# A change to a kernel

A Trainium2 kernel in Tile. Each change is traced through the code before it is run; then its result is given, and at the end why.

## The inputs

From the reference program:

~~~python
D_MODEL = 2048
BATCH = 1
SEQ = 512
DEPTH = 2
D_MIX = D_MODEL
HEAD_DIM = 128
N_HEADS_A = 8
N_HEADS_B = 8
D_A = N_HEADS_A * HEAD_DIM
D_B = N_HEADS_B * HEAD_DIM
IDX_HEADS = 16
IDX_DIM = 64
TOPK_MAX = 256
Q_BLOCK = 128
RET_CHUNK = 128
N_BUCKETS = 32
MAX_EXACT = 16
MAX_DISTANCE = 128
ROPE_BASE = 10000.0
EPS = 1e-6
IN_SIZES = (D_A, HEAD_DIM, HEAD_DIM, D_A, IDX_HEADS * IDX_DIM, IDX_DIM, IDX_HEADS, D_B, D_B, D_B, D_B)
N_IN = 2 * D_A + 2 * HEAD_DIM + IDX_HEADS * IDX_DIM + IDX_DIM + IDX_HEADS + 4 * D_B
kernel_name = "hymba_dsa_retnet_hybrid"
_drawn_inputs = setup_inputs
def setup_inputs(seed: int = 0) -> dict:
    key = jax.random.key(seed)
    ks = jax.random.split(key, 12)
    f32 = jnp.float32
    x = jax.random.normal(ks[0], (BATCH, SEQ, D_MODEL), f32)
    c = jax.random.normal(ks[1], (BATCH, D_MODEL), f32)
    positions = jnp.broadcast_to(jnp.arange(SEQ, dtype=jnp.int32)[None, :], (BATCH, SEQ))
    rel_bias = 0.5 * jax.random.normal(ks[2], (N_BUCKETS, N_HEADS_A), f32)
    norm_gain = 1.0 + 0.05 * jax.random.normal(ks[3], (DEPTH, D_MODEL), f32)
    w_mod = 0.5 * D_MODEL ** -0.5 * jax.random.normal(ks[4], (DEPTH, D_MODEL, 3 * D_MODEL), f32)
    b_mod = 0.02 * jax.random.normal(ks[5], (DEPTH, 3 * D_MODEL), f32)
    w_in = D_MODEL ** -0.5 * jax.random.normal(ks[6], (DEPTH, D_MODEL, N_IN), f32)
    q_norm_gain = 1.0 + 0.05 * jax.random.normal(ks[7], (DEPTH, HEAD_DIM), f32)
    k_norm_gain = 1.0 + 0.05 * jax.random.normal(ks[8], (DEPTH, HEAD_DIM), f32)
    ret_norm_gain = 1.0 + 0.05 * jax.random.normal(ks[9], (DEPTH, D_B), f32)
    w_out = D_MIX ** -0.5 * jax.random.normal(ks[10], (DEPTH, D_MIX, D_MODEL), f32)
    return {"x": x, "c": c, "positions": positions, "rel_bias": rel_bias,
            "norm_gain": norm_gain, "w_mod": w_mod, "b_mod": b_mod, "w_in": w_in,
            "q_norm_gain": q_norm_gain, "k_norm_gain": k_norm_gain,
            "ret_norm_gain": ret_norm_gain, "w_out": w_out}
def setup_inputs(seed=0):
    import zlib
    import numpy as np
    out = dict(_drawn_inputs(seed))
    spreads = {}
    factors = {'rel_bias': 3.762,
     'norm_gain': 2.748,
     'b_mod': 2.718,
     'q_norm_gain': 8.0,
     'k_norm_gain': 8.0,
     'ret_norm_gain': 5.435}
    for name, (base, spread) in spreads.items():
        noise = np.random.default_rng([zlib.crc32(name.encode()), seed]).standard_normal(out[name].shape)
        drawn = base * np.exp(spread * noise) if base else spread * noise
        out[name] = __import__('jax').numpy.asarray(drawn.astype(out[name].dtype))
    for name, factor in factors.items():
        out[name] = (out[name] * factor).astype(out[name].dtype)
    return out
~~~

## The kernel

This version passes the check below. Parts that the changes do not touch are left out, as marked.

~~~python
import math
from collections import deque
from contextlib import ExitStack
import numpy as np
import concourse.bass as bass
import concourse.tile as tile
from concourse import mybir
from concourse._compat import with_exitstack
F32 = mybir.dt.float32
F32R = mybir.dt.float32r
BF = mybir.dt.bfloat16
I32 = mybir.dt.int32
AF = mybir.ActivationFunctionType
OP = mybir.AluOpType
PSUM = bass.MemoryType.PSUM
DRAM = bass.MemoryType.DRAM
AX = mybir.AxisListType
P = 128
T = 512
NB = T // P
D = 2048
KT = D // P
DEPTH = 2
HA = 8
HB = 8
N_IN = 7504
QA, KA, VA, GA, QI, KI, WI, QB, KB, VB, GB = (
    0, 1024, 1152, 1280, 2304, 3328, 3392, 3408, 4432, 5456, 6480)
EPS = 1e-6
NEG = -1e30
REPL = -3e38
TOPK = 128
TI = T - TOPK
GBUFS = 28
QC = 256
W12, W11, W22, S3, S1, S2, S4 = range(7)
SEVEN = [("P1", W11, "B11"), ("P6", S2, "T2"), ("P7", S3, "T3"), ("P5", S1, "T1"),
         ("P2", W12, "B21"), ("P4", W22, "T4"), ("P3", S4, "B22")]
BUD = 4.0
MWBUFS = 2
MODN = [{"QA": 0.5, "GA": 1.0, "GB": 1.5, "OUT": 1.65}, {"QK": 0.5, "GA": 1.0}]
DEBUG = False
PLAN = [("S", 0, 0), ("E", 0, 0, 2, 0), ("S", 0, 1), ("E", 0, 0, 2, 1), ("E", 1, 0, 2),
# ... lines 44 to 46 left out
NE = 8
EARLY = [max(it[3] for it in PLAN if it[0] == "E" and it[1] == i) for i in range(NE)]
FREE = (2, 3, 4)
RMOD = 4.0
RBIAS, KBIAS = 6.0, 3
REST = [(0, 2, k) for k in range(16)] + [(1, q, k) for k in range(16) for q in (0, 1)] + [(1, 2, k) for k in range(16)]
HVA = 2
M0AHEAD = 4
MX0 = 2
WA, WS, WL = 24, 4, 8
C_ID, C_C, C_CAUS, C_INV, C_THR, C_BLK, C_ONE, C_END = 0, 128, 144, 272, 273, 274, 278, 406
C_BM, C_NG, C_RG, C_QG, C_KG, C_RB, C_RS, C_TOP, C_ALL = 406, 502, 534, 550, 552, 554, 562, 570, 571
def shape_constants():
# ... lines 60 to 69 left out
    cst[:, C_THR] = -np.tile((np.array(thr, np.float64) - 0.5).astype(np.float32), 4)
# ... lines 71 to 80 left out
def laid_out(host):
    cst, dec = shape_constants()
    prm = np.zeros((P, C_ALL - C_END), np.float32)
    def put(c0, rows):
        prm[:, c0 - C_END:c0 - C_END + rows.shape[0]] = rows.T
# ... lines 86 to 92 left out
    put(C_RB, np.tile(rel, (4, 1)).T)
    put(C_RS, np.tile(np.concatenate([np.zeros_like(rel[:1]), rel[:31]]), (4, 1)).T)
    put(C_TOP, np.tile(rel[31], 16)[None])
# ... lines 96 to 101 left out
    def __init__(self, W, cols, kper, kind, nt, act, evac, pool="pj", pre=None, post=None, name="", kr=(0, KT), t0=0):
        self.W, self.cols, self.kper, self.kind, self.nt = W, cols, kper, kind, nt
        self.act, self.evac, self.pool, self.pre, self.post, self.name = act, evac, pool, pre, post, name
        self.N = sum(w for _, w in cols)
        self.k0, self.k1 = kr
        self.t0 = t0
        self.nch = (self.k1 - self.k0) // kper
        self.ps = None
        self.by_ch = {}
@with_exitstack
def hybrid_trunk(ctx, tc, xt, positions, wmod, w_in, w_out, cst_d, dec_d, out):
    nc = tc.nc
    arena = ctx.enter_context(tc.tile_pool(name="arena", bufs=1))
    ring = ctx.enter_context(tc.tile_pool(name="ring", bufs=3))
    gen = ctx.enter_context(tc.tile_pool(name="gen", bufs=GBUFS))
    small = ctx.enter_context(tc.tile_pool(name="small", bufs=1))
    psum = ctx.enter_context(tc.tile_pool(name="psum", bufs=4, space=PSUM))
    dram = ctx.enter_context(tc.tile_pool(name="dram", bufs=1, space=DRAM))
# ... lines 120 to 127 left out
    def G(name, dt=F32):
        return gen.tile([P, T], dt, name=name, tag="g")
    def gen_mw(name, dt=F32):
        return gen.tile([P, D], dt, name=name, tag="mw", bufs=MWBUFS)
    def MW():
        return gen_mw("mw")
    def PX(name):
        return psum.tile([P, T], F32, name=name, tag="px")
    def A(i, name, dt=F32):
        return arena.tile([P, T], dt, name=name, tag=f"A{i}")
    def sm(name, n, tag=None, bufs=1, dt=F32):
        return small.tile([P, n], dt, name=name, tag=tag or name, bufs=bufs)
    def f(a):
        return a.bitcast(F32)
    def transposed(o, i, idn):
        nc.tensor.transpose(o, i, idn)
    cst = sm("cst", C_ALL)
    posi = gen.tile([P, T], I32, name="posi", tag="g")
# ... lines 146 to 155 left out
    xs_d = [xt.rearrange("(k p) t -> k p t", p=P), dram.tile([KT, P, T], F32, name="xs1")]
    bias_d = dram.tile([NB, P, HA, T], F32, name="bias_d")
# ... lines 158 to 160 left out
    def bm(l, o, n):
        return cst[:, C_BM + 3 * KT * l + o:C_BM + 3 * KT * l + o + n]
    def ng(l, o, n):
        return cst[:, C_NG + KT * l + o:C_NG + KT * l + o + n]
    MD = [sm(f"md{l}", 3 * KT) for l in range(DEPTH)]
    MB = [sm(f"mb{l}", 3 * KT) for l in range(DEPTH)]
# ... lines 167 to 171 left out
    def mod_col(l, q, k):
        n = 2 * k + q if q < 2 else 2 * KT + k
        return MD[l][:, n:n + 1]
    tasks = deque()
    flags = set()
    def spawn(g):
        tasks.append(g)
    def fill(budget):
        spent = 0.0
        for g in list(tasks):
            if spent >= budget:
                break
            while True:
                r = next(g, None)
                if r is None:
# ... lines 187 to 189 left out
                spent += cost
                if not again or spent >= budget:
                    break
    def need(flag):
        n = 0
        while flag not in flags:
            n += 1
            assert n < 10000 and tasks, flag
            fill(1e9)
        if n:
            print("drained for", flag, n)
    stream = []
    wf, whl = {}, {}
    st = {"dma": 0, "hi": 0, "split": 0, "i": 0, "mod": 0.0}
    seven = {}
    def seven_load(t, g, ch):
        w, col = g.W, g.cols[0][0]
        row = 2 * ch * P * D + col
        for o, at, gap in ((0, QC, P * D - QC), (2 * QC, 0, P * D + QC)):
            dma(t[:, o:o + 2 * QC].rearrange("p (b c) -> p b c", c=QC),
                bass.AP(tensor=w.tensor, offset=w.offset + row + at, ap=[[D, P], [gap, 2], [1, QC]]))
    def seven_hi(i):
        if "sum" not in seven:
            seven["sum"] = sm("wsum", D, tag="cb")
        w, s = wf[i], seven["sum"][:, i % 2 * 1024:(i % 2 + 1) * 1024]
        h = ring.tile([P, 1024], F32R, name="wh", tag="wh")
# ... lines 216 to 225 left out
        for sh, _, c in pieces:
            act(sh, s[:, c], AF.Copy)
        whl[i] = h, s, pieces
    def seven_lo(i):
        h, s, pieces = whl[i]
        lo = ring.tile([P, 1024], F32R, name="wl", tag="wl")
# ... lines 232 to 234 left out
        def part(q):
            if q < 3:
                return h[:, q * QC:(q + 1) * QC], lo[:, q * QC:(q + 1) * QC]
            c0 = (q - 3) * QC
            sh, sl, c = next(p for p in pieces if p[2].start <= c0 < p[2].stop)
            o = c0 - c.start
            return sh[:, o:o + QC], sl[:, o:o + QC]
        whl[i] = h, lo, part
    def load_chunk(i):
        g, ch = stream[i]
        t = G("wf") if i in FREE else ring.tile([P, 1024], F32, name="wf", tag="wf")
# ... lines 246 to 255 left out
        wf[i] = t
    def split_hi(i):
        g, ch = stream[i]
        if g.kind == "7":
            seven_hi(i)
            return
        n = g.kper * g.N
        h = G("wh", F32R) if i in FREE else ring.tile([P, 1024], F32R, name="wh", tag="wh")
        act(h[:, :n], wf[i][:, :n], AF.Copy)
        whl[i] = h
    def split_lo(i):
        g, ch = stream[i]
        if g.kind == "7":
            seven_lo(i)
            return
        n = g.kper * g.N
        lo = G("wl", F32R) if i in FREE else ring.tile([P, 1024], F32R, name="wl", tag="wl")
        tt(lo[:, :n], wf.pop(i)[:, :n], f(whl[i][:, :n]), op=OP.subtract)
        whl[i] = (whl[i], lo)
    def ahead(nd, ns, nh=0):
        while st["dma"] < min(nd, len(stream)):
            load_chunk(st["dma"])
            st["dma"] += 1
        while st["hi"] < min(max(ns, nh), len(stream)):
            split_hi(st["hi"])
            st["hi"] += 1
            if st["split"] < ns:
                split_lo(st["split"])
                st["split"] += 1
        while st["split"] < min(ns, len(stream)):
            split_lo(st["split"])
            st["split"] += 1
    def step(budget=3.0, modn=2):
# ... lines 289 to 296 left out
        if whl:
            state["gate"] = f(whl[max(whl)][1][:, :1])
        while st["mod"] >= 1.0:
            st["mod"] -= 1.0
            next(modgen, None)
        if not last:
            fill(budget)
        g.by_ch.get(ch, chunk_mm)(i)
# ... lines 305 to 310 left out
    def chunk_mm(i, only=None, late=None):
        g, ch = stream[i]
        if g.ps is None:
            g.ps = [psum.tile([P, T], F32, name=f"pj{n}", tag=g.pool) for n in range(g.nt)]
        end = only is None or only == g.kper - 1
        last = end and ch == g.nch - 1
        wh, wl = whl.pop(i) if end else whl[i]
# ... lines 318 to 341 left out
    def mod_add(l, q, k, w, lo=0, hi=D):
        init = mpart["t"] if lo else 0.0
        a = mod_col(l, q, k)
        if hi < D:
            a = mpart["t"] = sm("mp", 1, bufs=4)
        if "gate" in state:
            nc.gpsimd.tensor_copy(a, state["gate"])
        nc.vector.tensor_tensor_reduce(w[:, lo:hi], w[:, lo:hi], cb[:, lo:hi], scale=ng(l, k, 1) if q == 1 else 1.0,
                                       scalar=init, op0=OP.mult, op1=OP.add, accum_out=a)
    def mod_end(l, a, n):
        tt(MD[l][:, a:a + n], MD[l][:, a:a + n], MB[l][:, a:a + n], op=OP.add)
# ... lines 353 to 356 left out
    def mod0_loads(lim=None):
        while m0["load"] < len(steps0):
            n = m0["load"]
            b, lo, hi = steps0[n]
            done = steps0[m0["add"]][0] if m0["add"] < len(steps0) else 2 * KT
            if lim is not None and n >= lim or b >= done + M0AHEAD:
                break
            if lo == 0:
                keys = [("mw", m0["mw"] % MWBUFS)] + [("HP", j) for j in range(b // 4 + 1, KT // 2)]
                free = [k for k in keys if k not in m0_last or m0_last[k] < done - (b < 2 * KT - 4)]
                if not free:
                    break
                k = min(free, key=lambda k: m0_last.get(k, -1))
                if k[0] == "mw":
                    m0["mw"] += 1
                    m0_tile[b] = MW()
                else:
                    m0_tile[b] = arena.tile([P, D], F32, name="mw0", tag=f"HP{k[1]}")
# ... lines 375 to 377 left out
    def mod0_add():
        n = m0["add"]
        mod0_loads(n + 1)
        b, lo, hi = steps0[n]
        mod_add(0, b % 2, b // 2, m0_tile[b], lo, hi)
        end = b % 2 == 1 and hi == D
        if end:
            mod_end(0, b - 1, 2)
        m0["add"] += 1
        mod0_loads()
        return b // 2, end, (hi - lo) / D
    def mod_rest():
        tiles = {}
        def load(j, lo):
            if j < len(REST):
                if lo == 0:
                    tiles[j] = MW()
                dma(tiles[j][:, lo:lo + D // 2], wmod[2 * KT + j][:, lo:lo + D // 2])
# ... lines 396 to 408 left out
    HP = {}
    def HLT(k, name):
        if k % 2 == 0:
            HP[k // 2] = arena.tile([P, 4 * T], F32R, name=name, tag=f"HP{k // 2}")
        o = 2 * T * (k % 2)
        t = HP[k // 2][:, o:o + 2 * T]
        return t[:, :T], t[:, T:]
    def make_h(l, k, xt, rstd, between=None):
        u = G("u")
        hh, hl = HLT(k, "h")
        for c, r in zip(HALF, rstd) if isinstance(rstd, list) else [(slice(0, T), rstd)]:
            stt(u[:, c], xt[:, c], mod_col(l, 1, k), r, op0=OP.mult, op1=OP.mult)
            act(hh[:, c], u[:, c], AF.Identity, bias=mod_col(l, 0, k))
        if between:
            between()
        for c in HALF if isinstance(rstd, list) else [slice(0, T)]:
            stt(hl[:, c], u[:, c], mod_col(l, 0, k), f(hh[:, c]), op0=OP.add, op1=OP.subtract)
        Hh[k], Hl[k] = hh, hl
    def put_y(k, yt):
        hh, hl = HLT(k, "y")
        act(hh, yt, AF.Copy)
        tt(hl, yt, f(hh), op=OP.subtract)
        Hh[k], Hl[k] = hh, hl
    YT = {}
    def put_seven(p, y0, y1):
        a, b = slice(0, QC), slice(QC, 2 * QC)
        hp = arena.tile([P, 4 * T], F32R, name="y", tag=f"HP{p}")
# ... lines 436 to 444 left out
        def put(keys, src, th, oh, tl, ol):
            n = src.shape[-1]
            hi, lo = th[:, oh:oh + n], tl[:, ol:ol + n]
            act(hi, src, AF.Copy)
            tt(lo, src, f(hi), op=OP.subtract)
            for j, key in enumerate(keys):
                c = slice(j * QC, (j + 1) * QC)
                names[key] = hi[:, c], lo[:, c]
# ... lines 453 to 457 left out
    def hact(k):
        return Hh[k], Hl[k]
    def add_sq(ssq, xt, k):
        if k == 0:
            act(ssq, xt, AF.Square)
        else:
            q = G("sq")
            act(q, xt, AF.Square)
            tt(ssq, ssq, q, op=OP.add)
    wz = sm("wz", P, dt=BF)
    nc.vector.memset(wz, 0.0)
    def warm(n, on=None):
        if n:
            ps = PX("pw")
            if on is not None:
                mm(ps[:, P:P + 1], ones, on, start=True, stop=True)
            for _ in range(n):
                mm(ps[:, :P], wz, wz, start=True, stop=True)
    HALF = (slice(0, T // 2), slice(T // 2, T))
    def rstd_col(pss, n, then=None, tag="px"):
        r = sm("rcol", NB)
        nc.vector.tensor_reduce(r, pss[:, :n].rearrange("p (k j) -> p j k", j=NB), axis=AX.X, op=OP.add)
        act(r, r, AF.Sqrt, bias=eps, scale=1.0 / D)
        if then:
            then()
        nc.vector.reciprocal(r, r)
        state["prb"] = []
        for c in HALF:
            pb = psum.tile([P, T], F32, name="prb", tag=tag)[:, c]
# ... lines 487 to 490 left out
    def copy_rstd():
        state["rstd"] = G("rstd")
        for c, pb in zip(HALF, state.pop("prb")):
            act(state["rstd"][:, c], pb, AF.Copy)
    X = {}
    state = {}
    def load_x(k):
        X[k] = A(k, "xT")
        dma(X[k], xs_d[0][k])
    def row_sums(ps, q, col):
        for j in range(NB):
            mm(ps[:, col + j:col + j + 1], q[:, j * P:(j + 1) * P], ones[:, :1], start=True, stop=True)
        return col + NB
    def bcast_c(i):
        ps = PX("pc")
        for j in range(4):
            n = 4 * i + j
            mm(ps[:, j * P:(j + 1) * P], cs[:, n:n + 1].to_broadcast([P, P]), ident, start=True, stop=True)
        return ps
    def make_xr(k):
        if "prb" in state:
            for c, pb in zip(HALF, state["prb"]):
                tt(X[k][:, c], X[k][:, c], pb, op=OP.mult)
        else:
            tt(X[k], X[k], state["rstd"], op=OP.mult)
        return X[k]
    def make_h0(k, xr):
        hv = G("hv") if k < HVA else xr
        hh, hl = HLT(k, "h")
        act(hh, xr, AF.Identity, bias=mod_col(0, 0, k), scale=mod_col(0, 1, k))
        if k < HVA:
            ts(hv, xr, mod_col(0, 1, k), mod_col(0, 0, k), op0=OP.mult, op1=OP.add)
        else:
            act(hv, xr, AF.Identity, bias=mod_col(0, 0, k), scale=mod_col(0, 1, k))
        yield
        tt(hl, hv, f(hh), op=OP.subtract)
        Hh[k], Hl[k] = hh, hl
        yield
    def start():
        rot, bias = rot_tables(), bias_tables()
        for k in range(KT):
            load_x(k)
        dma(posi, bass.AP(tensor=positions.tensor, offset=positions.offset, ap=[[0, P], [1, T]]))
        mod0_loads(4)
        ahead(2, 0)
        mod0_loads(8)
        ahead(5, 0)
        warm(WA)
        act(cs, cst[:, C_C:C_C + KT], AF.Silu)
        act(sm("dummy", 1), cs[:, :1], AF.Sqrt, bias=eps, scale=0.0)
        bias_parts()
        pc = [bcast_c(i) for i in range(4)]
        def put_c(i):
            v = cb[:, i * T:(i + 1) * T]
            if i % 2:
                nc.vector.tensor_copy(v, pc[i])
            else:
                act(v, pc[i], AF.Copy)
        put_c(1)
        put_c(3)
        ind, pend = {}, []
        def get_ind(u):
            ind[u] = indicators(*UNITS[u])
        def begin(u):
            pend.append(unit_mm(*UNITS[u], ind[u]))
        def flush(n=0):
            while len(pend) > n:
                unit_end(*pend.pop(0))
        pss = psum.tile([P, T], F32, name="prs", tag="pj")
        ssq, col = G("ssq"), 0
        for k in range(KT):
            q = G("sq") if k else ssq
            act(q, X[k], AF.Square)
            if k in (3, 5):
                put_c(k - 3)
            if k % 3 == 0 and 0 < k < KT - 1:
                col = row_sums(pss, q, col)
                warm(WS if k < 12 else WL)
            elif k:
                tt(ssq, ssq, q, op=OP.add)
        col = row_sums(pss, ssq, col)
        act(onesr, ones, AF.Copy)
        mod0_add()
        rstd_col(pss, col, None, "pj")
        mod0_add()
        pos_tables()
        get_ind(0)
        ahead(3, 0, 1)
        mod0_add()
        mod0_add()
        begin(0)
        make_h(0, 0, X[0], state["prb"], lambda: ahead(3, 1))
        copy_rstd()
        ahead(3, 2)
        get_ind(1)
        flush()
        st.update(have=0, t=RMOD, tb=0.0, done=0)
        hgen, xr = {}, {}
        def get_xr(k):
            if k < KT and k not in xr:
                xr[k] = make_xr(k)
        def mod_step():
            if m0["add"] < len(steps0):
                b, lo, hi = steps0[m0["add"]]
                if b % 2 and hi == D:
                    get_xr(b // 2)
                k, end, size = mod0_add()
            else:
                end, size = False, 1
            for j in list(hgen):
                next(hgen.pop(j))
                st["have"] = j + 1
            if end:
                hgen[k] = make_h0(k, xr.pop(k))
                next(hgen[k])
                if k == 1:
                    next(hgen.pop(k))
                    st["have"] = k + 1
            return size
        st["have"] = 1
        ahead(7, 2)
        late, after = [], None
        for i, only, kend, cost in WORK:
            while st["have"] < kend:
                if DEBUG:
                    print("forced", i, st["have"], kend)
                mod_step()
            if kend == 2 and len(ind) == NEU:
                flags.add("early")
                ahead(5, 4)
                for u in range(1, NEU):
                    begin(u)
                    flush(1)
                flush()
                ind.clear()
            end = only is None or only == stream[i][0].kper - 1
            ahead(max(st["done"] + 3, i + 1), max(st["done"] + 1, i + 1))
            chunk_mm(i, only, late)
            st["done"] += end
            ns = st["done"] + 1 if end else 0
            ahead(0, 0, st["done"] + 2 if end else 0)
            st["t"] += cost
            unit = False
            if st["have"] >= KBIAS:
                if "pos" not in flags:
                    flags.add("pos")
                    next(bias)
                    for l in range(DEPTH):
                        ts(gqk[l], cst[:, C_QG + l:C_QG + l + 1], cst[:, C_KG + l:C_KG + l + 1], P ** -0.5,
                           op0=OP.mult, op1=OP.mult)
                st["tb"] += cost
                unit = st["tb"] >= RBIAS
                st["tb"] -= RBIAS * unit
            if unit:
                next(bias)
            ahead(ns + 3, ns)
            while st["t"] >= RMOD:
                st["t"] -= RMOD * mod_step()
            for ev, n, ps in late:
                ev(n, ps)
            late.clear()
            while stores and st["have"] > 1:
                stores.popleft()()
            if unit:
                next(bias)
        X.clear()
        st["i"] = NS
        while stores:
            stores.popleft()()
        spawn(rot)
        spawn(bias)
    def pre_l1(ch):
        for k in (2 * ch + 4, 2 * ch + 5):
            if 6 <= k < KT:
                make_h(1, k, X[k], state["rstd"])
        if ch == 7:
            X.clear()
    hp = {}
    def make_hh(k, hf):
        c = HALF[hf]
        if not hf:
            hp[k] = G("u")
            Hh[k], Hl[k] = HLT(k, "h")
        u = hp[k] if not hf else hp.pop(k)
        stt(u[:, c], X[k][:, c], mod_col(1, 1, k), state["prb"][hf], op0=OP.mult, op1=OP.mult)
        act(Hh[k][:, c], u[:, c], AF.Identity, bias=mod_col(1, 0, k))
        stt(Hl[k][:, c], u[:, c], mod_col(1, 0, k), f(Hh[k][:, c]), op0=OP.add, op1=OP.subtract)
    def s_halves(i):
        g = stream[i][0]
        w = [whl.pop(i + d) for d in range(3)]
        g.ps = [psum.tile([P, T], F32, name=f"pj{n}", tag=g.pool) for n in range(g.nt)]
        for hf in range(2):
            for d in range(3):
                for k in (2 * d, 2 * d + 1):
                    if hf or d:
                        make_hh(k, hf)
                for n in (2 * hf, 2 * hf + 1):
                    for kk in range(2):
                        ah, al = hact(2 * d + kk)
                        q, tb, o = g.ps[n][:, :g.N], slice(n * P, (n + 1) * P), slice(kk * g.N, (kk + 1) * g.N)
                        mm(q, ah[:, tb], w[d][0][:, o], start=d + kk == 0, stop=False)
                        mm(q, ah[:, tb], w[d][1][:, o], start=False, stop=False)
                        mm(q, al[:, tb], w[d][0][:, o], start=False, stop=False)
        copy_rstd()
    tab = {}
    stores = deque()
    def rot_tables():
        pos = tab["pos"]
        ang, n, r = G("ang"), G("nn"), G("rr")
        ts(ang, pos, cst[:, C_INV:C_INV + 1], None, op0=OP.mult)
        magic = 12582912.0
        ts(n, ang, 1.0 / (2 * math.pi), magic, op0=OP.mult, op1=OP.add)
        ts(n, n, magic, None, op0=OP.subtract)
        c1 = 6.28125
        c2 = float(np.float32(2 * math.pi - c1))
        c2 = float(np.frombuffer((np.frombuffer(np.float32(c2).tobytes(), np.uint32) & np.uint32(0xFFFFF000)).tobytes(), np.float32)[0])
        c3 = 2 * math.pi - c1 - c2
        stt(r, n, -c1, ang, op0=OP.mult, op1=OP.add)
        yield 2.0, False
        stt(r, n, -c2, r, op0=OP.mult, op1=OP.add)
        stt(r, n, -c3, r, op0=OP.mult, op1=OP.add)
        lim = 3.1415925
        ts(ang, r, lim, -lim, op0=OP.min, op1=OP.max)
        sin = sm("sin", T)
        cos = sm("cos", T)
        act(sin[0:64], ang[0:64], AF.Sin, scale=-1.0)
        act(sin[64:128], ang[64:128], AF.Sin)
        yield 1.5, False
        ts(r, r, math.pi / 2, None, op0=OP.add)
        ts(n, r, math.pi, -2 * math.pi, op0=OP.is_gt, op1=OP.mult)
        tt(r, r, n, op=OP.add)
        ts(r, r, lim, -lim, op0=OP.min, op1=OP.max)
        act(cos, r, AF.Sin)
        tab["sin"], tab["cos"] = sin, cos
        flags.add("rot")
        yield 1.8, False
    def pos_tables():
        pos = G("pos")
        nc.gpsimd.tensor_copy(pos, posi)
        pt = sm("pt", P)
        p4 = pos.rearrange("p (m l) -> p l m", l=4)
        for tl in range(4):
            act(pt[32 * tl:32 * tl + 32, :], p4[32 * tl:32 * tl + 32, tl, :], AF.Identity,
                bias=cst[32 * tl:32 * tl + 32, C_THR:C_THR + 1], scale=1.0)
        tab.update(pos=pos, pt=pt)
    def bias_parts():
        top = sm("top", 1)
        ts(top, cst[:, C_TOP:C_TOP + 1], 0.5, None, op0=OP.mult)
        bd = sm("bd", 32)
        rb = sm("rb", HA)
        tt(rb, cst[:, C_RB:C_RB + HA], cst[:, C_RS:C_RS + HA], op=OP.subtract)
        for tl in range(4):
            ts(bd[:, tl * HA:(tl + 1) * HA], rb, cst[:, C_BLK + tl:C_BLK + tl + 1], 0.5,
               op0=OP.mult, op1=OP.mult)
        parts = []
        for i in range(3):
            b = sm(f"bd{i}", 32, dt=BF)
            nc.vector.tensor_copy(b, bd)
            if i < 2:
                tt(bd, bd, b, op=OP.subtract)
            parts.append(b)
        tab.update(top=top, parts=parts)
    UNITS = [(3, 0), (3, 1)]
    NEU = len(UNITS)
    UNITS += [(j, q) for j in range(NB) for q in range(8) if (j, q) not in UNITS]
    def indicators(j, q, tile_=None):
        w = P * (j + 1)
        ind = []
        for i in range(2):
            t = gen.tile([P, 2 * T], BF, name="ind", tag="g") if tile_ is None else tile_[:, 2 * T * i:2 * T * (i + 1)]
            for u in range(2):
                col = 32 * j + 4 * q + 2 * i + u
                v = t[:, u * T:u * T + w]
                act(v, tab["pos"][:, :w], AF.Sign, bias=tab["pt"][:, col:col + 1], scale=-1.0)
                ind.append(v)
        return ind
    def unit_mm(j, q, ind):
        w = P * (j + 1)
        ps = PX("pb")
        for i in range(3):
            for tau in (3, 0, 1, 2):
                mm(ps[32 * tau:32 * tau + 32, :w], tab["parts"][i], ind[tau],
                   start=i == 0, stop=i == 2, tile_position=(0, 32 * tau))
        return j, q, ps
    def unit_end(j, q, ps):
        w = P * (j + 1)
        bt = G("bt")
        act(bt[:, :w], ps[:, :w], AF.Identity, bias=tab["top"])
        def store():
            (dma if st["i"] else nc.gpsimd.dma_start)(out=bias_d[j].rearrange("(q r) h s -> q (r h) s", q=8)[q][:, :w], in_=bt[:, :w])
        stores.append(store)
    def bias_tables():
        todo = deque(UNITS[NEU:])
        def take(n):
            units = [todo.popleft() for _ in range(min(n, len(todo)))]
            t = gen.tile([P, 8 * T], BF, name="ind", tag="mw", bufs=MWBUFS) if n > 1 and units else None
            return [(*u, indicators(*u, t and t[:, 4 * T * m:4 * T * (m + 1)])) for m, u in enumerate(units)]
        nxt = take(1)
        yield 0.0, False
        while nxt:
            now, nxt = nxt, []
            if not st["i"]:
                nxt = take(1)
            done = [unit_mm(*u) for u in reversed(now)]
            if not st["i"]:
                yield 0.0, False
            for u in done:
                unit_end(*u)
            if st["i"]:
                while stores:
                    stores.popleft()()
                nxt = nxt or take(2)
            yield 0.0, False
        flags.add("bias")
    def layer(l):
        W_in, W_out = w_in[l], w_out[l]
        first = l == 0
        L = {}
        def evac_s(j, ps):
            if j == 0:
                L["VH"], L["VL"] = G("vah", F32R), G("val", F32R)
                L["KT"], L["KI2"] = G("ktok"), G("ki2")
                L["WI"] = sm("wi", NB * 16, bufs=1)
                L["ssk"] = sm("ssk", NB)
            s = slice(j * P, (j + 1) * P)
            act(L["KT"][:, s], ps[:, 0:P], AF.Copy)
            act(L["VH"][:, s], ps[:, P:2 * P], AF.Copy)
            nc.vector.tensor_copy(L["KI2"][:, j * P:j * P + 64], ps[:, 256:320])
            tt(L["VL"][:, s], ps[:, P:2 * P], f(L["VH"][:, s]), op=OP.subtract)
            nc.vector.tensor_copy(L["WI"][:, j * 16:(j + 1) * 16], ps[:, 320:336])
            nc.vector.tensor_copy(L["KI2"][:, j * P + 64:(j + 1) * P], L["KI2"][:, j * P:j * P + 64])
            if j == NB - 1:
                spawn(s_task())
        def s_task():
            ki2, kt, ssk = L["KI2"], L["KT"], L["ssk"]
            scr = G("scr")
            for j in range(NB):
                act(scr[:, :P], kt[:, j * P:(j + 1) * P], AF.Square, accum_out=ssk[:, j:j + 1])
            rk = sm("rk", NB)
            act(rk, ssk, AF.Sqrt, bias=eps, scale=1.0 / P)
            nc.vector.reciprocal(rk, rk)
            for j in range(NB):
                ts(kt[:, j * P:(j + 1) * P], kt[:, j * P:(j + 1) * P], rk[:, j:j + 1], None, op0=OP.mult)
            ps = PX("pki")
            for j in range(NB):
                transposed(ps[:, j * P:(j + 1) * P], ki2[:, j * P:(j + 1) * P], ident)
            L["KIH"], L["KIL"] = G("kih", F32R), G("kil", F32R)
            act(L["KIH"], ps, AF.Copy)
            tt(L["KIL"], ps, f(L["KIH"]), op=OP.subtract)
            acc = {}
            for j in range(1, NB):
                a = G("iacc")
                nc.gpsimd.memset(a[:, :j * P], 0.0)
                nc.gpsimd.tensor_copy(a[:, j * P:(j + 1) * P], caus)
                acc[j] = a
            L["acc"] = acc
            flags.add(("ki", l))
            yield 2.5, False
            ps = PX("pka")
            for j in range(NB):
                transposed(ps[:, j * P:(j + 1) * P], kt[:, j * P:(j + 1) * P], ident)
            L["KH"], L["KL"] = G("kh", F32R), G("kl", F32R)
            act(L["KH"], ps, AF.Copy, scale=gqk[l])
            stt(L["KL"], ps, gqk[l], f(L["KH"]), op0=OP.mult, op1=OP.subtract)
            flags.add(("ka", l))
            yield 0.6, False
        SAB = {}
        def evac_qi(base):
            def ev(n, ps):
                nt = base + n
                sa = A(2 * nt, "sa", F32R)[:, :TI]
                sb = A(2 * nt + 1, "sb", F32R)[:, :TI]
                ps = ps[:, :TI]
                act(sa[0:64], ps[0:64], AF.Copy)
                act(sb[64:128], ps[64:128], AF.Copy)
                tt(sa[64:128], ps[0:64], f(sa[0:64]), op=OP.subtract)
                tt(sb[0:64], ps[64:128], f(sb[64:128]), op=OP.subtract)
                SAB[nt] = (sa, sb)
                spawn(idx_task(nt))
            return ev
        done_idx = []
        def idx_task(nt):
            while ("ki", l) not in flags:
                yield 0.0, False
            sa, sb = SAB.pop(nt)
            yield 0.0, False
            for j in range(1, NB):
                w = P * (j + 1)
                jb = slice((j - 1) * P, j * P)
                pp = [PX("pdot"), PX("pdot")]
                for hd, s in enumerate((sa, sb)):
                    mm(pp[hd][:, :w], s[:, jb], L["KIH"][:, :w], start=True, stop=False)
                for hd, s in enumerate((sa, sb)):
                    mm(pp[hd][:, :w], s[:, jb], L["KIL"][:, :w], start=False, stop=True)
                a = L["acc"][j]
                for hd in range(2):
                    r = G("relu")
                    act(r[:, :w], pp[hd][:, :w], AF.Relu)
                    c0 = j * 16 + 2 * nt + hd
                    stt(a[:, :w], r[:, :w], L["WI"][:, c0:c0 + 1], a[:, :w], op0=OP.mult, op1=OP.add)
                yield 2 * (w + 66) / 960, False
            done_idx.append(nt)
            if len(done_idx) == 8:
                flags.add(("idx", l))
                spawn(topk_task())
        def topk_task():
            L["mask"] = {0: caus}
            for j in range(1, NB):
                w = P * (j + 1)
                a = L["acc"][j]
                m8 = sm("m8", 8, bufs=2)
                for r in range(TOPK // 8):
                    nc.vector.max(m8, a[:, :w])
                    nc.vector.match_replace(a[:, :w], m8, a[:, :w], REPL)
                    yield 2 * (w + 66) / 960, True
                ts(a[:, :w], a[:, :w], -2e38, NEG, op0=OP.is_ge, op1=OP.mult)
                L["mask"][j] = a
            flags.add(("mask", l))
            yield 0.3, False
        vc = {}
        def evac_vb(half):
            def ev(j, ps):
                m = sm("vm", 4, bufs=2 * NB)
                t = G("vc")
                for n in range(4):
                    act(t[:, n * P:(n + 1) * P], ps[:, n * P:(n + 1) * P], AF.Copy, accum_out=m[:, n:n + 1])
                ts(m, m, -1.0 / P, None, op0=OP.mult)
                vc[half, j] = t, m
            return ev
        def evac_qk(g):
            got = {}
            def ev(n, ps):
                if n == 0 and first:
                    need("rot")
                if n == 0 and g == 0:
                    need(("idx", l))
                b = A(2 * n, "rb_")
                t = A(8 + 2 * g + n, "ra_") if 2 * g + n < 8 else G("ra_")
                act(b[0:64], ps[64:128], AF.Copy)
                act(b[64:128], ps[0:64], AF.Copy)
                tt(t, ps, tab["cos"], op=OP.mult)
                got[n] = (b, t)
                if n == 3:
                    spawn(rot_task(g, got))
            return ev
        def rot_task(g, got):
            hl = {}
            for n in (0, 2, 1, 3):
                b, t = got.pop(n)
                tt(b, b, tab["sin"], op=OP.mult)
                tt(t, t, b, op=OP.add)
                hi = A(2 * n, "rh", F32R)
                lo = A(2 * n + 1, "rl", F32R)
                act(hi, t, AF.Copy)
                tt(lo, t, f(hi), op=OP.subtract)
                hl[n] = (hi, lo)
                if n == 2:
                    spawn(ret_task(2 * g, hl[0], hl[2]))
                if n == 3:
                    spawn(ret_task(2 * g + 1, hl[1], hl[3]))
                yield 1.8, n in (0, 1)
        def ret_task(h, q, k):
            (qh, ql), (kh, kl) = q, k
            while h > 0 and ("sc", l, h - 1) not in flags:
                yield 0.0, False
            dk, dk2 = G("dec"), G("dec2")
            dma(dk, dec_d[h][:, :T])
            dma(dk2, dec_d[h][:, T:])
            vh, vl = G("vh", F32R), G("vl", F32R)
            o = (h % 4) * P
            for j in range(NB):
                v, m = vc[h // 4, j]
                v, m = v[:, o:o + P], m[:, h % 4:h % 4 + 1]
                act(vh[:, j * P:(j + 1) * P], v, AF.Identity, bias=m)
                stt(vl[:, j * P:(j + 1) * P], v, m, f(vh[:, j * P:(j + 1) * P]), op0=OP.add, op1=OP.subtract)
            yield 0.8, True
            S = {}
            def scores(ps, o, j, c0):
                n = T - c0
                kb = slice(j * P, (j + 1) * P)
                dst = ps[:, o:o + n]
                mm(dst, kh[:, kb], qh[:, c0:], start=True, stop=False)
                mm(dst, kh[:, kb], ql[:, c0:], start=False, stop=False)
                mm(dst, kl[:, kb], qh[:, c0:], start=False, stop=True)
            def split(ps, d, width):
                s, sh, sl = G("s"), G("sh", F32R), G("sl", F32R)
                tt(s[:, :width], ps[:, :width], d[:, :width], op=OP.mult)
                act(sh[:, :width], s[:, :width], AF.Copy)
                tt(sl[:, :width], s[:, :width], f(sh[:, :width]), op=OP.subtract)
                return sh, sl
            ps = PX("psc")
            scores(ps, 0, 0, 0)
            a = split(ps, dk, T)
            S[0] = (a, 0)
            ps = PX("psc")
            scores(ps, 0, 1, P)
            a = split(ps, dk, 384)
            S[1] = (a, 0)
            yield 2.2, False
            ps = PX("psc")
            scores(ps, 0, 2, 2 * P)
            scores(ps, 256, 3, 2 * P)
            a = split(ps, dk2, T)
            S[2], S[3] = (a, 0), (a, 256)
            flags.add(("sc", l, h))
            yield 1.1, False
            ps = PX("pret")
            for j in range(NB):
                (sh, sl), o = S[j]
                n = max(T - j * P, 256)
                vb = slice(j * P, (j + 1) * P)
                dst = ps[:, T - n:]
                mm(dst, vh[:, vb], sh[:, o:o + n], start=j == 0, stop=False)
                mm(dst, vh[:, vb], sl[:, o:o + n], start=False, stop=False)
                mm(dst, vl[:, vb], sh[:, o:o + n], start=False, stop=j == NB - 1)
            sq = G("rsq")
            act(sq, ps, AF.Square)
            y = A(8 + h, "ret")
            act(y, ps, AF.Copy)
            sqh, sql = G("rsqh", F32R), G("rsql", F32R)
            act(sqh, sq, AF.Copy)
            tt(sql, sq, f(sqh), op=OP.subtract)
            yield 0.8, False
            ps = PX("pvar")
            mm(ps, onesr, sqh, start=True, stop=False)
            mm(ps, onesr, sql, start=False, stop=True)
            act(sq, ps, AF.Sqrt, bias=eps, scale=1.0 / P)
            r = G("rinv")
            nc.vector.reciprocal(r, sq)
            yield 4.3, False
            stt(y, y, cst[:, C_RG + HB * l + h:C_RG + HB * l + h + 1], r, op0=OP.mult, op1=OP.mult)
            Y[8 + h] = y
            flags.add(("ret", l, h))
            yield 0.6, False
        Y = {}
        def evac_qa(g):
            got = {}
            def ev(j, ps):
                if j == 0:
                    need(("sc", l, HB - 1))
                    got["ss"] = sm("ssq4", 4 * NB, bufs=2)
                q = got[j] = G("qtok")
                act(q, ps, AF.Copy)
                scr = G("qsq")
                for n in range(4):
                    act(scr[:, :P], ps[:, n * P:(n + 1) * P], AF.Square,
                        accum_out=got["ss"][:, 4 * j + n:4 * j + n + 1])
                if j == NB - 1:
                    spawn(rq_task(g, got))
            return ev
        def rq_task(g, got):
            rq = got["ss"]
            act(rq, rq, AF.Sqrt, bias=eps, scale=1.0 / P)
            nc.vector.reciprocal(rq, rq)
            for j in range(NB):
                q3 = got[j].rearrange("p (h d) -> p h d", d=P)
                tt(q3, q3, rq[:, 4 * j:4 * j + 4].unsqueeze(2).to_broadcast([P, 4, P]), op=OP.mult)
            yield 2.4, False
            while ("mask", l) not in flags or "bias" not in flags:
                yield 0.0, False
            for n in range(4):
# ... lines 1052 to 1058 left out
                tt(ql, ps, f(qh), op=OP.subtract)
                spawn(att_task(h, qh, ql))
                if n == 3:
                    got.clear()
                yield 0.6, n % 2 == 0
        pairs = {}
        def att_task(h, qh, ql):
            bt = {}
            for key, js in (("a", (0, 1)), ("b", (2,)), ("c", (3,))):
                t = G("bias")
                o = 0
                for j in js:
# ... lines 1071 to 1074 left out
            yield 0.0, False
            while h > 0 and ("att1", l, h - 1) not in flags:
                yield 0.0, False
            Lt = {}
            def logits(ps, o, j):
                w = max(P * (j + 1), 256)
                qb = slice(j * P, (j + 1) * P)
                dst = ps[:, o:o + w]
                mm(dst, qh[:, qb], L["KH"][:, :w], start=True, stop=False)
                mm(dst, qh[:, qb], L["KL"][:, :w], start=False, stop=False)
                mm(dst, ql[:, qb], L["KH"][:, :w], start=False, stop=True)
            def soft(j, ps, o):
                t, bo = bt[j]
                w = P * (j + 1)
                v = t[:, bo:bo + w]
                mx, su = sm("mx", 1, bufs=6), sm("su", 1, bufs=6)
                tt(v, ps[:, o:o + w], v, op=OP.add)
                nc.vector.tensor_tensor_reduce(v, v, L["mask"][j][:, :w], scale=1.0, scalar=-3e38,
                                               op0=OP.add, op1=OP.max, accum_out=mx)
                ts(mx, mx, -1.0, None, op0=OP.mult)
                act(v, v, AF.Exp, bias=mx, accum_out=su)
                nc.vector.reciprocal(su, su)
                Lt[j] = (v, su)
# ... lines 1098 to 1108 left out
            soft(3, ps, 0)
            flags.add(("att1", l, h))
            for j in range(NB):
                v, su = Lt[j]
# ... lines 1113 to 1118 left out
            PT = {}
# ... lines 1120 to 1142 left out
            for e in range(2):
# ... lines 1144 to 1147 left out
                Y[h - 1 + e] = y
                flags.add(("att", l, h - 1 + e))
            yield 0.0, False
        def evac_g(base):
            def ev(n, ps):
                k = base + n
                need(("att", l, k) if k < 8 else ("ret", l, k - 8))
                s = G("silu")
                act(s, ps, AF.Silu)
                tt(Y[k], Y[k], s, op=OP.mult)
            return ev
        def post_seven(ch):
            for p in (ch - 1,) if 0 < ch < 7 else (6, 7) if ch == 7 else ():
                put_seven(p, Y.pop(2 * p), Y.pop(2 * p + 1))
        def seven_chunk(i):
            g, ch = stream[i]
            if g.ps is None:
                g.ps = {}
                for n, (prod, _, _) in enumerate(SEVEN):
                    t = psum.tile([P, T], F32, name="p7", tag="px" if n < 4 else "pj")
                    own = g.end and prod == "P3"
                    u = psum.tile([P, T], F32, name="p7", tag="pj") if own else t
                    g.ps[prod] = t, [t[:, :QC], u[:, :QC] if own else t[:, QC:]], own
            chs = range(ch, min(ch + 2, g.nch)) if g.end and ch == g.nch - 2 else range(ch, ch + 1)
            parts = [whl.pop(i + d)[2] for d in range(len(chs))]
            last = chs[-1] == g.nch - 1
            for prod, q, b in SEVEN:
# ... lines 1175 to 1185 left out
                if last:
                    if prod in g.fin and not own:
                        for m in range(2):
                            seven_fin(g, prod, m)
# ... lines 1190 to 1193 left out
        def xs_of(d, g, i, t):
            k = 4 * g.idx + 2 * i
            return d[k:k + 2, :, t * QC:(t + 1) * QC].rearrange("k p c -> p k c")
        def halves(v):
            return v.rearrange("p (k c) -> p k c", c=QC)
        outv = out.rearrange("(k p) t -> k p t", p=P)
        def pre_seven(g):
            def pre(ch):
                if ch == g.nch - 3:
                    for i, t in ((0, 0), (0, 1), (1, 0), (1, 1)) if g.end else ((0, 1),):
                        res[i, t] = G("xr")
                        dma(halves(res[i, t]), xs_of(xs_d[l], g, i, t))
            return pre
        def gated(g, i, v):
            for m in range(2):
                c = slice(m * QC, (m + 1) * QC)
                act(v[:, c], v[:, c], AF.Copy, scale=mod_col(l, 2, 4 * g.idx + 2 * i + m))
        def seven_put(g, i, t, v):
            gated(g, i, v)
            if g.end:
                r = res.pop((i, t))
                tt(v, v, r, op=OP.add)
            else:
                nc.gpsimd.dma_start(out=halves(v), in_=xs_of(xs_d[l], g, i, t), accum_op=OP.add)
            (dma if g.end else nc.gpsimd.dma_start)(out=xs_of(outv, g, i, t), in_=halves(v))
        def seven_base(g, prod, i, t, v):
            gated(g, i, v)
            r = res.pop((i, t))
            tt(r, r, v, op=OP.add)
            g.fin[prod] = i, t, r
        def seven_fin(g, prod, m):
            i, t, r = g.fin[prod]
            c = slice(m * QC, (m + 1) * QC)
            k = 4 * g.idx + 2 * i + m
            stt(r[:, c], g.ps[prod][1][m], mod_col(l, 2, k), r[:, c], op0=OP.mult, op1=OP.add)
            dma(outv[k][:, t * QC:(t + 1) * QC], r[:, c])
        def seven_out(g, prod):
# ... lines 1231 to 1242 left out
            elif prod == "P5":
# ... lines 1244 to 1249 left out
                seven_put(g, 1, 1, v)
            elif prod not in g.fin:
                i, v = (0, u.pop("1")) if prod == "P2" else (1, u.pop("3"))
                tt(v, ps, v, op=OP.add)
                seven_put(g, i, 0, v)
        def post_last(ch):
            for k in (2 * ch, 2 * ch + 1) if ch < 6 else (12, 13, 14, 15) if ch == 7 else ():
                put_y(k, Y.pop(k))
        xr = {}
        ss = {}
        def pre_out(g):
            def pre(ch):
                if ch == 0:
                    for n in range(4):
                        t = G("xr")
                        dma(t, xs_d[l][4 * g + n])
                        xr[4 * g + n] = t
            return pre
# ... lines 1268 to 1285 left out
        def out_halves(i):
# ... lines 1287 to 1290 left out
            for hf, c in enumerate(HALF):
                q = [G("sq") for _ in range(2)]
                for n in range(4):
                    k = KT - 4 + n
                    ps = psum.tile([P, T], F32, name="po", tag=("px", "pj")[hf])[:, :nh]
# ... lines 1296 to 1314 left out
                nc.vector.tensor_reduce(r, pss[:, :6].rearrange("p (k j) -> p j k", j=2), axis=AX.X, op=OP.add)
                act(r, r, AF.Sqrt, bias=eps, scale=1.0 / D)
                nc.vector.reciprocal(r, r)
                pb = PX("prb")[:, c]
                for j in range(2):
                    mm(pb[:, j * P:(j + 1) * P], r[:, j:j + 1].to_broadcast([P, P]), ident, start=True, stop=True)
                state["prb"].append(pb)
                if not hf:
                    make_hh(0, 0)
                    make_hh(1, 0)
            ss.clear()
        gs = []
        S = Group(W_in, [(KA, 256), (KI, 80)], 2, "tok", 4, hact, evac_s, pre=None if first else pre_l1, name="S")
        part = {}
        def keep(key, w):
            def ev(n, ps):
                t = G("part")[:, :w]
                act(t, ps[:, :w], AF.Copy)
                part[key, n] = t
            return ev
        def joined(keys, evac, w, base=0):
            def ev(n, ps):
                t = G("join")[:, :w]
                tt(t, ps[:, :w], part.pop(keys[n]), op=OP.add)
                evac(base + n, t)
            return ev
        if first:
            def more(key, w):
                def ev(n, ps):
                    t = part[key, n]
                    tt(t, ps[:, :w], t, op=OP.add)
                return ev
            made = {}
            for it in PLAN:
                only = None
                if it[0] == "S":
                    if ("S", it[1]) not in made:
                        made["S", it[1]] = len(gs)
                        gs.append((S, it[1]))
                    ids = [made["S", it[1]]]
                    only = it[2] if len(it) > 2 else None
                else:
                    _, i, a, b = it[:4]
                    only = it[4] if len(it) > 4 else None
                    if (i, a, b) not in made:
                        cols = [(QI + 256 * i, 256)] if i < 4 else [(QB + P * (i - 4), P), (KB + P * (i - 4), P)]
                        kper = next(k for k in (4, 3, 2) if (b - a) % k == 0)
                        t0 = TOPK if i < 4 else 0
                        g = Group(W_in, cols, kper, "t", 2, hact, (more if a else keep)(i, T - t0), pool="px", name="B", kr=(a, b), t0=t0)
                        made[i, a, b] = [len(gs) + ch for ch in range(g.nch)]
                        gs += [(g, ch) for ch in range(g.nch)]
                    ids = made[i, a, b]
                for i in ids:
                    g, ch = gs[i]
                    k0 = g.k0 + ch * g.kper
                    n = 1 if only is not None else g.kper
                    WORK.append((i, only, k0 + (g.kper if only is None else only + 1), n * (1.85 if g is S else 1.36)))
            seq = [Group(W_in, [(QI + 512 * i, 512)], 2, "t", 4, hact,
# ... lines 1373 to 1393 left out
        else:
            for n in range(4):
# ... lines 1396 to 1399 left out
                g.pre = pre_seven(g)
                g.idx, g.end, g.u, g.fin = n, n == 3, {}, {}
                seq.append(g)
        if first:
# ... lines 1404 to 1412 left out
    WORK = []
    for l in range(DEPTH):
        gs = layer(l)
        stream.extend(gs)
        if l == 0:
            n0, NS = len(gs), max(w[0] for w in WORK) + 1
    with tc.manual_schedule():
        start()
    modgen = mod_rest()
    for i in range(NS, len(stream)):
        step(BUD, MODN[i >= n0].get(stream[i][0].name, 0) if not n0 - MX0 <= i < n0 else 0)
    while tasks:
        fill(1e9)
_INS = ["x", "c", "positions", "rel_bias", "norm_gain", "w_mod", "b_mod", "w_in",
        "q_norm_gain", "k_norm_gain", "ret_norm_gain", "w_out"]
def kernel(**inputs):
    import concourse.bacc as _bacc
    from concourse.bass_utils import run_bass_kernel_spmd as _run
    nc = _bacc.Bacc("TRN2", target_bir_lowering=False, num_devices=1, dynamic_dma_scratch_size=1024)
    arrays, args = {}, []
    for name, a in laid_out({n: np.ascontiguousarray(inputs[n]) for n in _INS}).items():
        arrays[f"in_{name}_dram"] = a
        args.append(nc.dram_tensor(f"in_{name}_dram", a.shape, mybir.dt.from_np(a.dtype),
                                   kind="ExternalInput").ap())
    args.append(nc.dram_tensor("out_0_dram", (D, T), F32, kind="ExternalOutput").ap())
# ... lines 1438 to 1442 left out
~~~

## The check

Each version is built for the chip and then run in the instruction-level simulator with its race detector on. The run must end, and the outputs must be finite and agree with the reference within bounds. A version can fail by a data race, a semaphore race, a deadlock, NaN or inf, wrong values, a read of memory that it has not written, or a refusal by the build. The simulator fills memory that was never written with NaN and refuses most reads of bytes that still belong to an earlier tile. Tile gives a tile its slot at its first write; tiles of one tag take their slots in the order in which the code first writes them, while other ready work may be reordered; a deadlock over slots is found when the kernel is built. The race detector takes semaphore waits and drains, with what follows from them, as order. Queue order serves between TensorE's matmuls and transposes, except in the row-tile case below; on another engine it does not order a compute instruction's write after an earlier compute instruction's read, whatever the distance. It also counts as data races, when nothing orders them, two engines on one PSUM bank and 32-partition quadrant, reads included; two matmuls from different row tiles of one tiling mode into one bank and quadrant; and two Pool instructions in which different Q7 cores both read or both write the same 16 partitions, the cores being counted from each operand's start partition. A wait on an engine's compute instruction covers its earlier compute instructions. Most reads of SBUF or PSUM bytes last written under another tensor's name are refused, padding included.

## Change 1, to the kernel above

~~~diff
--- before.py
+++ after.py
@@ -657,8 +657,12 @@
         st["i"] = NS
         while stores:
             stores.popleft()()
+        def bias_rest():
+            while ("idx", 0) not in flags:
+                yield 0.0, False
+            yield from bias
         spawn(rot)
-        spawn(bias)
+        spawn(bias_rest())
     def pre_l1(ch):
         for k in (2 * ch + 4, 2 * ch + 5):
             if 6 <= k < KT:
@@ -873,7 +877,6 @@
             while ("ki", l) not in flags:
                 yield 0.0, False
             sa, sb = SAB.pop(nt)
-            yield 0.0, False
             for j in range(1, NB):
                 w = P * (j + 1)
                 jb = slice((j - 1) * P, j * P)
~~~

### Trace

1. The diff, hunk by hunk.
- Hunk 1, end of `start()`: `spawn(bias)` becomes `spawn(bias_rest())`, which yields until `("idx", 0)` is in `flags` and then resumes `bias`. It moves the remaining bias units later in the trace. Touched: tag "mw" (`ind`, bufs 2), tag "px" (`pb`, 4 banks), tag "g" (`bt`, 28 slots), `tab["pos"]`, `bias_d`, flag "bias".
- Hunk 2, `idx_task`: the `yield 0.0, False` after `SAB.pop(nt)` goes, so block j=1 is traced in the visit that pops. Touched: `pdot` ("px"), `relu` ("g"), `sa`/`sb` (tags A0..A15), `L["acc"]`.

2. Removed waits. Neither hunk holds an instruction or a semaphore. Only the trace order changes, and Tile derives its waits from that order.

3. Does the trace end? `("idx", 0)` is added when `len(done_idx) == 8`. `idx_task` waits only on `("ki", l)`, set in `s_task`, and neither needs "bias". `rq_task` loops on `"bias" not in flags`, yielding at cost 0. `need(("att", l, k))` calls `fill(1e9)`, which visits `bias_rest` each pass. At most 30 units remain (32 less NEU=2), two a visit, far below 10000 passes. `yield from` passes the tuples on, and the end gives `None` as before. No cycle of flags forms.

4. Resuming the generator late. `start()` calls `next(bias)` once, then twice per unit, so it rests at a loop-end yield, with `nxt` holding one unit whose `ind` is already written (two "g" tiles). On resume `st["i"] = NS` is non-zero. First trip: `unit_mm` on the held unit, `unit_end`, store, `take(2)`. Middle trip: two `pb` tiles, both read by `unit_end` in the same visit, two stores. Last: `todo` empty, `nxt = []`, flag added. Each `pb` is read before the yield, so no "px" bank is held over a yield.

5. Is `bias_d` read before it is written? `att_task` is spawned only after the `rq_task` loop sees "bias", and all stores are popped before that flag. The loads in `att_task` are left out; the printed flag puts them after the stores in trace order. `pos`, `pt`, `top` and `parts` are written in `start()` under the same names.

6. Hunk 2, data. `sa` and `sb` are written in `ev` before `spawn(idx_task(nt))`. `KIH`, `KIL` and `acc[1..3]` are written before `flags.add(("ki", l))`, and `WI` before `s_task` is spawned. Trips: j=1, w=256, c0=16+2nt+hd; j=3, w=512, c0 at most 48+14+1=63 of 64. Both `pdot` banks are read by Relu within the trip. The sixteen additions to `acc[j]` are all traced before `topk_task`. Rewrites of A0, A2, A4, A6 in `evac_qk` follow `need(("idx", l))`. These lines close the question.

7. Tag "mw", two slots. `take(2)` writes `ind` as [P, 4096] bf16, 8192 bytes, the size of `MW()`. It is held over one yield and read by `unit_mm` at the next visit. `mod_rest` takes `MW()` tiles from the same tag, and `MODN[0]` lists QA, GA, GB and OUT only, so in layer 0 `modgen` advances from QA on. Can delayed units now meet it? After idx come the QK groups and eight retention tasks, where `fill` runs each chunk. `bias_rest` sits second in `tasks`, ahead of later tasks, at cost 0. `evac_qa` also drains through `need(("sc", l, HB - 1))`. With at most 15 pair visits needed, the overlap is small or nil. An overlap could stall if `ind` waited on a slot whose reader is traced later. The group order, `step` and the body of `mod_rest` are left out, so the printed lines show no such cycle and no proof against it.

8. Tag "g", 28 slots. `pos` and the two held `ind` tiles now live until idx ends, and `pos` until the last `indicators`. That is up to three more live slots in the idx phase and one in the QK phase. Against this, the `bt` traffic leaves the idx phase. In the QK phase the long-lived tiles are `acc` (3), `KH`, `KL`, `VH`, `VL`, up to eight `vc`, and `pos`: 16. One `ret_task` adds up to about 11 (`dk`, `dk2`, `vh`, `vl`, six `sh`/`sl`, `s`), and `bt` adds two briefly. That is near 28, but `s` and `bt` free through readers already traced. The count of `part` tiles depends on the left-out PLAN lines, so the peak cannot be totalled.

9. Weighing. No fault follows for certain from the printed lines. Ranked first among the possible ones is a slot deadlock at build on "g" or "mw" (steps 7, 8); data faults are closed by steps 5 and 6. The riskiest moved access is the late `bias_d` store, closed by `while ("mask", l) not in flags or "bias" not in flags`. The version is expected to pass.

Verdict before the run: it passes the check (chance of passing: 72 in 100).

### Result

The version deadlocked.

~~~text
DeadlockException: Deadlock detected!
Tile ind_2948 (needed by I-2949, InstActivation from kernel.py::768) is waiting for a slot of tag 'mw' of pool 'gen' (bufs=2); all of that tag's slots are held by ind_2781, ind_2865.
Tile rr_2015 (needed by I-2019, InstTensorScalarPtr from kernel.py::712) is waiting for a slot of tag 'g' of pool 'gen' (bufs=28); all of that tag's slots are held by ang_2013, iacc_2004, iacc_2007, iacc_2010, ind_1887, ind_1890, kih_2000, kil_2001, nn_2014, part_483, part_485, part_511, part_513, part_536, part_538, part_565, part_567, part_611, part_613, part_664, part_666, part_765, part_767, part_833, part_835, pos_332, vah_1943, val_1944.
Tile pj0_2323 (needed by I-2327, InstMatmult from kernel.py::326) is waiting for a slot of tag 'pj' of pool 'psum' (bufs=4); all of that tag's slots are held by pj0_2020, pj1_2021, pj2_2022, pj3_2023.
Tile wh_2353 (needed by I-2354, InstActivation from kernel.py::264) is waiting for a slot of tag 'wh' (without tag= or offset=, a tile's tag is its name) of pool 'ring' (bufs=3); all of that tag's slots are held by wh_2131, wh_2161, wh_2271.
Tile wf_2429 (needed by I-2430, InstDMACopy from kernel.py::254) is waiting for a slot of tag 'wf' (without tag= or offset=, a tile's tag is its name) of pool 'ring' (bufs=3); all of that tag's slots are held by wf_2159, wf_2269, wf_2351.
If the tiles on a line above must be live at the same time, raise bufs= for their tag or give some of them another tag.
  line 1441, in kernel: with tile.TileContext(nc) as tc:
~~~

## Trying a fix

The `g` line belongs to `rr_2015`: its 28 holders are 16 `part`, 3 `iacc`, `ind_1887`, `ind_1890`, `kih`, `kil`, `ang`, `nn`, `pos`, `vah` and `val`. Step 8 counted the held `ind` pair but left this moment and the 16 `part` tiles untotalled. `bias` rests with one unit's pair written in `nxt`. Formerly its `unit_mm`, which needs no `g` tile, was traced on the next bias visit and could free the pair ahead of `rr`. `while ("idx", 0) not in flags` now puts those readers after idx, whose `join` and `relu` tiles must follow `rr` in `g`: a cycle. The `mw`, `pj`, `wh` and `wf` lines are likely consequences. A repair can trace the held unit's reads before the pause. One visit of `bias` does so; the other units stay deferred, and the removed yield is not at fault.

~~~diff
--- before.py
+++ after.py
@@ -659,4 +659,5 @@
             stores.popleft()()
         def bias_rest():
+            yield next(bias)
             while ("idx", 0) not in flags:
                 yield 0.0, False
~~~

The first visit of `bias_rest` traces the held unit's matmuls, store and next `take(2)` as the passing version did, so both `ind` slots can free for `rr`. The next pair waits in one `mw` tile through idx, while the printed `MODN` gives layer 0 no earlier use. `pos` still holds one `g` slot into the QK phase, where leftover `part`, `vc` and retention tiles come near 28; late bias units could also meet `mod_rest` in `mw`. Those are the main risks. Chance of passing: 66 in 100.

The patched version passed the check.

The run confirms that tracing one bias visit before the pause frees the build, and the check then passes; the patched version was not run on a chip. The patch cures the fault for the check and adds no wait of its own. It gives up the deferral of one unit, and of the two units' indicators that `take(2)` then writes and holds in one "mw" tile. The run gives no "g" peak for the QK phase.

## Why change 1 failed

By the check's description, tiles of one tag are first written in code order, and by the usual accounting a slot frees only after the last access to its tile, here for the `ind` pair its last reader. The try leaves out why the held unit's matmuls could not run early: their `pb` queues in "px" behind all 48 `pdot` tiles (8 tasks, 3 blocks, 2 each), whose banks free only through `G("relu")`. Before the change, `spawn(bias)` traced that `unit_mm` within the first visits, likely ahead of every `pdot`.

On a chip. The build stops while the instructions are being ordered, so no program exists and nothing reaches a chip.

The trace in hindsight. Step 8 noted "up to three more live slots in the idx phase", then summed the QK phase and closed with "The count of `part` tiles depends on the left-out PLAN lines, so the peak cannot be totalled." Printed code points to that count: `NE = 8` groups, `nt` 2 and one `G("part")` per call of the `ev` that `keep` returns make 16. With the other holders and `rr` the demand is 29 against 28. No step visited `rot_tables`, which takes three "g" tiles at its first visit.

At that moment only the two `ind` tiles are extra, since `pos` was held there before the change too. Step 7 also placed `bias_rest` second in `tasks`; `kih_2000` precedes `ang_2013`, so `s_task` stood ahead of `rot`, and `bias_rest` began third. Step 9 named the deadlock as possible, yet its expectation of a pass rested on the count that step 8 left open.

To carry over. When a change moves the readers of pool tiles already written to a later place in the trace, as by delaying a generator that holds them, total that tag's live tiles at each allocation inside the delay. Then check whether any holder can be freed without a later tile of the same tag, following its readers through the other tags that they queue in.
